# A change to a kernel

A Trainium2 kernel in Tile. Each change is traced through the code before it is run; then its result is given, and at the end why.

## The inputs

From the reference program:

~~~python
D_MODEL = 1024
BATCH = 1
SEQ = 1024
DEPTH = 1
D_FF = 2816
CONV_K = 4
CHUNK = 64
EPS = 1e-6
GDN_HEADS = 8
GDN_HEAD_DIM = 128
GDN_W = GDN_HEADS * GDN_HEAD_DIM
SSM_HEADS = 16
SSM_HEAD_DIM = 64
SSM_GROUPS = 2
SSM_STATE = 128
SSM_W = SSM_HEADS * SSM_HEAD_DIM
SSM_BC_W = 2 * SSM_GROUPS * SSM_STATE
MIX_W = GDN_W + SSM_W
IN_W = 4 * GDN_W + 2 * GDN_HEADS + 2 * SSM_W + SSM_BC_W + SSM_HEADS
DT_MIN = 0.001
DT_MAX = 0.1
A_MIN = 1.0
A_MAX = 16.0
kernel_name = "hybrid_gdn_mamba2_macaron"
_drawn_inputs = setup_inputs
def setup_inputs(seed: int = 0) -> dict:
    key = jax.random.key(seed)
    ks = jax.random.split(key, 23)
    f32 = jnp.float32
    def dense(k, shape, fan_in):
        return jax.random.normal(k, shape, f32) * (fan_in ** -0.5)
    def gain(k, shape):
        return 1.0 + 0.02 * jax.random.normal(k, shape, f32)
    def dt_bias(k, n):
        dt = jnp.exp(jax.random.uniform(k, (DEPTH, n), f32, math.log(DT_MIN), math.log(DT_MAX)))
        return dt + jnp.log(-jnp.expm1(-dt))
    def a_log(k, n):
        return jnp.log(jax.random.uniform(k, (DEPTH, n), f32, A_MIN, A_MAX))
    return {
        "x": jax.random.normal(ks[0], (BATCH, SEQ, D_MODEL), f32),
        "ffn1_norm": gain(ks[1], (DEPTH, D_MODEL)),
        "ffn1_w_gate": dense(ks[2], (DEPTH, D_MODEL, D_FF), D_MODEL),
        "ffn1_w_up": dense(ks[3], (DEPTH, D_MODEL, D_FF), D_MODEL),
        "ffn1_w_down": dense(ks[4], (DEPTH, D_FF, D_MODEL), D_FF),
        "mix_norm": gain(ks[5], (DEPTH, D_MODEL)),
        "w_in": dense(ks[6], (DEPTH, D_MODEL, IN_W), D_MODEL),
        "gdn_conv_w": dense(ks[7], (DEPTH, CONV_K, 3 * GDN_W), CONV_K),
        "gdn_a_log": a_log(ks[8], GDN_HEADS),
        "gdn_dt_bias": dt_bias(ks[9], GDN_HEADS),
        "gdn_norm_w": gain(ks[10], (DEPTH, GDN_HEAD_DIM)),
        "ssm_conv_w": dense(ks[11], (DEPTH, CONV_K, SSM_W + SSM_BC_W), CONV_K),
        "ssm_conv_b": 0.02 * jax.random.normal(ks[12], (DEPTH, SSM_W + SSM_BC_W), f32),
        "ssm_a_log": a_log(ks[13], SSM_HEADS),
        "ssm_dt_bias": dt_bias(ks[14], SSM_HEADS),
        "ssm_d": 1.0 + 0.1 * jax.random.normal(ks[15], (DEPTH, SSM_HEADS), f32),
        "ssm_norm_w": gain(ks[16], (DEPTH, SSM_W)),
        "w_out": dense(ks[17], (DEPTH, MIX_W, D_MODEL), MIX_W),
        "ffn2_norm": gain(ks[18], (DEPTH, D_MODEL)),
        "ffn2_w_gate": dense(ks[19], (DEPTH, D_MODEL, D_FF), D_MODEL),
        "ffn2_w_up": dense(ks[20], (DEPTH, D_MODEL, D_FF), D_MODEL),
        "ffn2_w_down": dense(ks[21], (DEPTH, D_FF, D_MODEL), D_FF),
        "final_norm": gain(ks[22], (D_MODEL,)),
    }
def setup_inputs(seed=0):
    import zlib
    import numpy as np
    out = dict(_drawn_inputs(seed))
    spreads = {}
    factors = {'ffn1_norm': 5.068,
     'mix_norm': 2.769,
     'gdn_norm_w': 53.665,
     'ssm_conv_b': 19.326,
     'ssm_norm_w': 119.6,
     'ffn2_norm': 28.744,
     'final_norm': 22.579,
     'ssm_d': 39.44}
    for name, (base, spread) in spreads.items():
        noise = np.random.default_rng([zlib.crc32(name.encode()), seed]).standard_normal(out[name].shape)
        drawn = base * np.exp(spread * noise) if base else spread * noise
        out[name] = jnp.asarray(drawn.astype(out[name].dtype))
    for name, factor in factors.items():
        out[name] = (out[name] * factor).astype(out[name].dtype)
    return out
~~~

## The kernel

This version passes the check below. Parts that the changes do not touch are left out, as marked.

~~~python
from contextlib import ExitStack, nullcontext
import numpy as np
import concourse.bacc as bacc
import concourse.bass as bass
import concourse.tile as tile
from concourse import bass_utils, mybir
from concourse._compat import with_exitstack
from concourse.masks import make_identity
F32 = mybir.dt.float32
F32R = mybir.dt.float32r
I32 = mybir.dt.int32
BF16 = mybir.dt.bfloat16
AF = mybir.ActivationFunctionType
ALU = mybir.AluOpType
AX = mybir.AxisListType
PSUM = bass.MemoryType.PSUM
DRAM = bass.MemoryType.DRAM
P = 128
L = 1024
D = 1024
NB = L // P
NK = D // P
D_FF = 2816
NF2 = D_FF // 256
EPS = 1e-6
GH = 8
SH = 16
NG = GH + SH
DOWN_STEPS = [(i, min(2, NF2 - i)) for i in range(0, NF2, 2)]
COL_Q, COL_K, COL_V, COL_GZ = 0, 1024, 2048, 3072
COL_BA = 4096
COL_SZ = 4112
COL_XS = 5136
COL_B = 6160
COL_C = 6416
COL_DT = 6672
NEG = -1.0e30
@with_exitstack
def kernel_body(
    ctx: ExitStack, tc: tile.TileContext,
    x, ffn1_norm, ffn1_w_gate, ffn1_w_up, ffn1_w_down, mix_norm, w_in,
    gdn_conv_w, gdn_a_log, gdn_dt_bias, gdn_norm_w,
    ssm_conv_w, ssm_conv_b, ssm_a_log, ssm_dt_bias, ssm_d, ssm_norm_w, w_out,
    ffn2_norm, ffn2_w_gate, ffn2_w_up, ffn2_w_down, final_norm, out,
):
    nc = tc.nc
    V, A, G, T = nc.vector, nc.scalar, nc.gpsimd, nc.tensor
    ps = ctx.enter_context(tc.tile_pool(name="ps", bufs=1, space=PSUM))
    dram = ctx.enter_context(tc.tile_pool(name="dram", bufs=1, space=DRAM))
    const = ctx.enter_context(tc.tile_pool(name="const", bufs=1))
    wp = ctx.enter_context(tc.tile_pool(name="wp", bufs=2))
    ha = ctx.enter_context(tc.tile_pool(name="ha", bufs=1, reuse_waits="tile"))
    PS_BUFS = {"pj": 3, "mx": 2, "sc": 2, "oo": 1}
    def psum(tag):
        return ps.tile([P, 512], F32, name="ps_" + tag, tag=tag, bufs=PS_BUFS[tag])
    x_v = x[0].rearrange("(b p) d -> p b d", p=P)
    out_v = out[0].rearrange("(b p) d -> p b d", p=P)
    x_scr = dram.tile([P, NB, D], F32, name="x_scr")
    z_scr = [dram.tile([P, L], F32, name=f"z_scr{i}") for i in range(GH)]
# ... lines 60 to 66 stand in the diff
    ident = const.tile([P, P], F32, name="ident")
    make_identity(nc, ident)
    triu = const.tile([P, P], F32, name="triu")
    G.memset(triu, 1.0)
    G.affine_select(out=triu, in_=triu, compare_op=ALU.is_ge, fill=0.0, base=0,
                    pattern=[[1, P]], channel_multiplier=-1)
    ones = const.tile([P, P], F32, name="ones")
    G.memset(ones, 1.0)
    cols = const.tile([P, 96 + 48 + 12 + 9 + 24], F32, name="cols")
    cw_g = cols[:, 0:96].rearrange("p (t c) -> p t c", t=4)
    cw_s = cols[:, 96:144].rearrange("p (t c) -> p t c", t=4)
    cb_s = cols[:, 144:156]
    nw = cols[:, 156:165]
    nrm = [cols[:, 165 + 8 * i:173 + 8 * i] for i in range(3)]
    def load_cols(pool):
        st = pool.tile([96, P], F32, name="colst", tag="q")
        st2 = pool.tile([93, P], F32, name="colst2", tag="q")
        G.dma_start(out=st, in_=gdn_conv_w[0].rearrange("t (c p) -> (t c) p", p=P))
        G.dma_start(out=st2[0:48], in_=ssm_conv_w[0].rearrange("t (c p) -> (t c) p", p=P))
        G.dma_start(out=st2[48:60], in_=ssm_conv_b[0].rearrange("(c p) -> c p", p=P))
        G.dma_start(out=st2[60:61], in_=gdn_norm_w)
        G.dma_start(out=st2[61:69], in_=ssm_norm_w[0].rearrange("(c p) -> c p", p=P))
        for i, w in enumerate((ffn1_norm, mix_norm, ffn2_norm)):
            G.dma_start(out=st2[69 + 8 * i:77 + 8 * i], in_=w[0].rearrange("(c p) -> c p", p=P))
        pc = psum("mx")
        T.transpose(pc[:, 0:96], st, ident[0:96, 0:96])
        last = T.transpose(pc[:, 96:189], st2, ident[0:93, 0:93])
        return last, V.tensor_copy(cols, pc[:, 0:189])
    def rsqrt_into(pool, y, v, tag):
        n = v.shape[1]
        V.tensor_scalar(out=y.bitcast(I32), in0=v.bitcast(I32), scalar1=-0.5,
                        scalar2=1597463007.0, op0=ALU.mult, op1=ALU.add)
        t = pool.tile([P, n], F32, name="rs_t", tag=tag)
        for _ in range(3):
            V.scalar_tensor_tensor(out=t, in0=y, scalar=-0.5, in1=v, op0=ALU.mult, op1=ALU.mult)
            V.tensor_tensor(out=t, in0=t, in1=y, op=ALU.mult)
            V.scalar_tensor_tensor(out=y, in0=t, scalar=1.5, in1=y, op0=ALU.add, op1=ALU.mult)
    def mm3(o, wh, wl, mh, ml, first, last):
        T.matmul(o, lhsT=wh, rhs=mh, start=first, stop=False)
        T.matmul(o, lhsT=wh, rhs=ml, start=False, stop=False)
        T.matmul(o, lhsT=wl, rhs=mh, start=False, stop=last)
    def wsplit(pool, st, tag):
        sh = list(st.shape)
        hi = pool.tile(sh, F32R, name="whi" + tag, tag="whi" + tag)
        lo = pool.tile(sh, F32R, name="wlo" + tag, tag="wlo" + tag)
        for j in range(2):
            if sh[1] < NK:
                n = sh[1] // 2
                sl = (slice(None), slice(j * n, (j + 1) * n))
# ... lines 116 to 120 left out
    def load_cols_w(w, c0, c1=None):
        st = wp.tile([P, NK, 256], F32, name="wst", tag="wst")
        wv = w.rearrange("(k p) c -> p k c", p=P)
        if c1 is None:
            nc.sync.dma_start(out=st, in_=wv[:, :, c0:c0 + 256])
        else:
            nc.sync.dma_start(out=st[:, :, 0:P], in_=wv[:, :, c0:c0 + P])
# ... lines 128 to 145 left out
    def normalise(half, pool, xt, tags=None, jtag=None):
# ... lines 147 to 150 left out
        for i in range(4):
# ... lines 152 to 162 left out
            xns.append(xn)
        return xns
    def normalise_pairs(pool, xt, jtag):
        junk = ha.tile([P, 2, D], BF16, name="junk2", tag=jtag)
        sums = [pool.tile([P, 2], F32, name="ss") for _ in range(2)]
# ... lines 168 to 245 left out
    A_GROUPS = ((3, 2, 1, 5), (4, 7, 6))
    def a_load(w, p):
        raw = wp.tile([P, NK, 256], F32, name="wst", tag="wst")
        nc.sync.dma_start(out=raw, in_=w.rearrange("(k p) c -> p k c", p=P)[:, :, p * 256:(p + 1) * 256])
        return raw
    def a_ops(pool, *prods):
        hi = wp.tile([P, 4, 4, P], F32R, name="ah", tag="whi")
        lo = wp.tile([P, 4, 4, P], F32R, name="al", tag="wlo")
        for i, (raw, m, ops) in enumerate(prods):
            a11, a12 = raw[:, 0:4, 0:P], raw[:, 4:8, 0:P]
            a21, a22 = raw[:, 0:4, P:2 * P], raw[:, 4:8, P:2 * P]
# ... lines 257 to 288 left out
    def gate_up_all(pool, H, w_gate, w_up, scr, raws, ops, last, work, tail, side):
# ... lines 290 to 293 left out
        def next_load():
            raws.pop(0)
            if loads:
                pn, wn = loads.pop(0)
                raws.append(a_load(wn, pn))
# ... lines 299 to 302 left out
                for st in ops:
                    prod(H, st["c12"], st, 5, False)
        s12, s21 = (wtile(True, name) for name in ("sg12", "sg21"))
        nxt = [{}]
        def gated(o, bank, j):
            if j == 0:
                return A.activation(out=o, in_=bank, func=AF.Silu)
            return V.tensor_tensor(out=o, in0=bank, in1=o, op=ALU.mult)
        with tc.issue_after(last[0].ins), tc.issue_after(last[1].ins):
            for j, st in enumerate(ops):
                q, pp = st["m3"], st["m2"]
                V.tensor_tensor(out=q, in0=q, in1=pp, op=ALU.subtract)
                V.tensor_tensor(out=pp, in0=st["c21"], in1=q, op=ALU.add)
                V.tensor_tensor(out=pp, in0=pp, in1=st["c12"], op=ALU.subtract)
                if j == 0:
                    gated(s12, st["c12"], 0)
                    silu = gated(s21, st["c21"], 0)
                    grp = a_ops(pool, *((raws[0], m, nxt[0]) for m in A_GROUPS[0]))
        with tc.issue_after(silu.ins), tc.issue_after(grp[0].ins), tc.issue_after(grp[1].ins):
            grp = a_ops(pool, *((raws[0], m, nxt[0]) for m in A_GROUPS[1]))
        next_load()
        with tc.issue_after(grp[1].ins):
            gated(s12, ops[1]["c12"], 1)
            gated(s21, ops[1]["c21"], 1)
            for st in ops:
                V.tensor_tensor(out=st["m2"], in0=st["m7"], in1=st["m2"], op=ALU.add)
                V.tensor_tensor(out=st["m6"], in0=st["m6"], in1=st["m3"], op=ALU.add)
        for st in ops:
            open_bank(H, st, "c1", 1, None, "sc")
        def first_hid(after):
            with tc.issue_after(after[1].ins):
                for j, st in enumerate(ops):
                    pp, r = st["m2"], st["m6"]
                    V.tensor_tensor(out=pp, in0=st["c1"], in1=pp, op=ALU.add)
                    V.tensor_tensor(out=r, in0=st["c1"], in1=r, op=ALU.add)
                    if j == 0:
                        A.activation(out=pp, in_=pp, func=AF.Silu)
                        A.activation(out=r, in_=r, func=AF.Silu)
                        s11, s22 = pp, r
                V.tensor_tensor(out=s11, in0=pp, in1=s11, op=ALU.mult)
                V.tensor_tensor(out=s22, in0=r, in1=s22, op=ALU.mult)
                hid_store(work, scr, 0, s12, s22, s11, s21)
        sg = None
        for i, (p, w) in enumerate(todo):
            if i < 2:
                continue
            gate = w is w_gate
            st = nxt.pop(0)
            if i + 1 < len(todo):
                nxt.append({})
            def prep(grp):
                if grp or i % 4 == 2:
                    next(side, None)
                if nxt:
                    made = a_ops(pool, *((raws[0], m, nxt[0]) for m in A_GROUPS[grp]))
                    if i == 2 and grp == 0:
                        first_hid(made)
                elif tail:
                    tail.pop(0)()
                if raws and grp == 1:
                    next_load()
            def wt(name):
                return wtile(gate, name)
            open_bank(H, st, "c12", 3, pool.tile([P, 512], F32, name="m3", tag="q"))
            open_bank(H, st, "c21", 2, wt("m2"))
            open_bank(H, st, "c11", 1, wt("m1"))
            q, pp, r = st["m3"], st["m2"], st["m1"]
            V.tensor_tensor(out=q, in0=q, in1=pp, op=ALU.subtract)
            V.tensor_tensor(out=r, in0=r, in1=q, op=ALU.add)
            prod(H, st["c12"], st, 5, False)
            prep(0)
            prod(H, st["c21"], st, 4, False)
            V.tensor_tensor(out=pp, in0=st["c21"], in1=q, op=ALU.add)
            V.tensor_tensor(out=pp, in0=pp, in1=st["c12"], op=ALU.subtract)
            if gate:
                s12, s21 = wt("sg12"), wt("sg21")
                A.activation(out=s12, in_=st["c12"], func=AF.Silu)
                A.activation(out=s21, in_=st["c21"], func=AF.Silu)
            else:
                s11, s12, s21, s22 = sg
                V.tensor_tensor(out=s12, in0=st["c12"], in1=s12, op=ALU.mult)
                V.tensor_tensor(out=s21, in0=st["c21"], in1=s21, op=ALU.mult)
            prod(H, st["c11"], st, 7, False)
            V.tensor_tensor(out=pp, in0=st["c11"], in1=pp, op=ALU.add)
            open_bank(H, st, "c22", 6, None)
            prep(1)
            V.tensor_tensor(out=r, in0=st["c22"], in1=r, op=ALU.add)
            if gate:
                A.activation(out=pp, in_=pp, func=AF.Silu)
                A.activation(out=r, in_=r, func=AF.Silu)
                sg = pp, s12, s21, r
            else:
                V.tensor_tensor(out=s11, in0=pp, in1=s11, op=ALU.mult)
                V.tensor_tensor(out=s22, in0=r, in1=s22, op=ALU.mult)
                hid_store(work, scr, p, s12, s22, s11, s21)
    HID_OPS = {1: (0, 3, ALU.add), 2: (2, 3, ALU.add), 3: (0,), 4: (3,), 5: (0, 1, ALU.add),
               6: (2, 0, ALU.subtract), 7: (1, 3, ALU.subtract)}
    W_OPS = {1: (0, 3, ALU.add), 2: (0,), 3: (1, 3, ALU.subtract), 4: (2, 0, ALU.subtract), 5: (3,),
             6: (0, 1, ALU.add), 7: (2, 3, ALU.add)}
    DOWN_ORDER = (3, 2, 5, 4, 1, 6, 7)
    BANKS_A, BANKS_B = ("pj", "pj", "pj", "oo"), ("sc", "sc", "mx", "mx")
    def hid_store(work, scr, p, *blk):
        for m in DOWN_ORDER:
            x, *y = HID_OPS[m]
            t = blk[x]
            if y:
                t = work.tile([P, 512], F32, name="hs", tag="hs", bufs=5)
                V.tensor_tensor(out=t, in0=blk[x], in1=blk[y[0]], op=y[1])
            i = p - p % 2
            nc.sync.dma_start(out=scr[m, i][:, p - i], in_=t)
    class Down:
        def __init__(self, w_down, scr, tail):
            self.tail = tail
            self.wv = w_down.rearrange("(p j r) d -> r j p d", j=2, r=P)
            self.scr = scr
            self.todo = [(m, i, n) for m in DOWN_ORDER for i, n in DOWN_STEPS]
            self.ready, self.cnt = [], 0
            self.keep = {}
            self.side = iter(())
        def block(self, m, blk, i, n, raw):
            first, tags = {0: (2, ("h3", "h4", "h5")), 3: (3, ("h0", "h1", "h2"))}.get(blk, (None, None))
            if first is None or m == 7:
                t = raw[:, 0:n]
            else:
                if m == first and i % 4 == 0:
                    self.keep[blk, i // 4] = ha.tile([P, 2, 2, 512], F32, name=f"keep{blk}", tag=tags[i // 4])
                t = self.keep[blk, i // 4][:, i % 4 // 2, 0:n]
                if m != first:
                    return t
# ... lines 432 to 438 stand in the diff
            m, i, n = self.todo.pop(0)
            c, self.cnt = self.cnt, self.cnt + 1
            raw = wp.tile([P, 2, 2, 512], F32, name="wst", tag="wst")
            x, *y = W_OPS[m]
            src = self.block(m, x, i, n, raw[:, 0])
            other = self.block(m, y[0], i, n, raw[:, 1]) if y else None
            hraw = hbp[0].tile([P, 2, 512], F32, name="hraw", tag=f"b{3 + c % 3}")
            nc.sync.dma_start(out=hraw[:, 0:n], in_=self.scr[m, i])
            if y:
                V.tensor_tensor(out=raw[:, 0, 0:n], in0=src, in1=other, op=y[1])
                src = raw[:, 0, 0:n]
            w = wp.tile([P, 2, 2, 512], F32R, name="wd", tag=("whi", "wlo")[c % 2])
            th = "b3" if self.tail > 3 and not self.todo else f"b{c % 3}"
            h = hbp[0].tile([P, 2, 2, 512], F32R, name="hid", tag=th)
            split(h[:, 0, 0:n], h[:, 1, 0:n], hraw[:, 0:n])
            self.last = split(w[:, 0, 0:n], w[:, 1, 0:n], src)
            self.ready.append((h, w, n))
    def down_all(dtmp, xt, x_src, dn, before_last, first_done, early, done):
        def temps(name, pool, tags):
            ts = [pool.tile([P, 2, 512], F32, name=name, tag=tag) for tag in tags]
            return [ts[i // 2][:, i % 2] for i in range(4)]
        def product(bank, h, w, n, i, first, last):
            bs = slice(i * P, (i + 1) * P)
            for k in range(n):
                hh, hl, wh, wl = h[:, 0, k, bs], h[:, 1, k, bs], w[:, 0, k], w[:, 1, k]
                T.matmul(bank, lhsT=hh, rhs=wh, start=first and k == 0, stop=False, skip_group_check=True)
                T.matmul(bank, lhsT=hh, rhs=wl, start=False, stop=False, skip_group_check=True)
                m = T.matmul(bank, lhsT=hl, rhs=wh, start=False, stop=last and k == n - 1, skip_group_check=True)
            return m
        def acc(o, bank, other=None, scale=0.5):
            V.scalar_tensor_tensor(out=o, in0=bank, scalar=scale, in1=o if other is None else other,
                                   op0=ALU.mult, op1=ALU.add)
        def half(ts):
            return [xt[4 - 4 * (ts // 2) + i][:, ts % 2 * 512:(ts % 2 + 1) * 512] for i in range(4)]
        x11, x12, x21, x22 = (half(ts) for ts in range(4))
        fresh = {3: "A", 2: "B", 1: "A", 6: "B"}
        cur = {}
        end = len(DOWN_STEPS) - 1
        for m in DOWN_ORDER:
            if m == 2:
                for b in range(NB):
                    nc.sync.dma_start(out=xt[b], in_=x_src[:, b])
            if m in fresh:
                cur[fresh[m]] = [psum(t) for t in (BANKS_A if fresh[m] == "A" else BANKS_B)]
            banks = cur["A" if m in (3, 5, 1, 7) else "B"]
            steps = []
            for s, (_, n) in enumerate(DOWN_STEPS):
                h, w, _ = dn.ready.pop(0)
                dn.prep()
                if m == 7 and not dn.todo and before_last:
                    before_last.pop()()
                steps.append((h, w, n, s))
                if m == 7 and end - dn.tail < s < end:
                    continue
                for i in range(4):
                    with tc.issue_after(mm.ins) if i and len(steps) > 1 else nullcontext():
                        for h, w, n, z in steps:
                            mm = product(banks[i], h, w, n, i, m in fresh and z == 0, z == end)
                    if m == 7 and s == end:
                        acc(x11[i], banks[i])
                        done(i)
                steps = []
            if m == 3:
                m3 = temps("m3", dtmp, ("m0", "m1"))
                for i in range(4):
                    A.mul(out=m3[i], in_=banks[i], mul=0.5)
            elif m == 2:
                m2 = temps("m2", ha, ("h6", "h7"))
                for i in range(4):
                    A.mul(out=m2[i], in_=banks[i], mul=0.5)
                    V.tensor_tensor(out=m3[i], in0=m3[i], in1=m2[i], op=ALU.subtract)
            elif m == 5:
                for i in range(4):
                    acc(m2[i], banks[i], m3[i], -0.5)
                    acc(x12[i], banks[i])
                    V.tensor_tensor(out=x11[i], in0=x11[i], in1=m2[i], op=ALU.add)
                    V.tensor_tensor(out=x22[i], in0=x22[i], in1=m3[i], op=ALU.add)
            elif m == 4:
                for i in range(4):
                    acc(x11[i], banks[i])
                    acc(x21[i], banks[i])
            elif m == 1:
                for i in range(4):
                    acc(x22[i], banks[i])
            elif m == 6:
                for i in range(4):
                    acc(x22[i], banks[i])
                first_done()
                for i in range(4):
                    early(i)
    win = w_in[0]
    w_seq = []
    for un in range(4):
        if un % 2 == 0:
# ... lines 533 to 540 stand in the diff
            w_ready.append(load_cols_w(win, *w_seq.pop(0)))
    def next_w():
# ... lines 543 to 556 stand in the diff
                parts = [raws.part(dt) for dt in (F32R, F32R)]
                split(*parts, src)
                for i, t in enumerate(parts):
                    nc.sync.dma_start(out=wu_scr[c][:, IN_ORDER.index(m), i], in_=t.bitcast(F32))
            def summed(x, y, op):
                t = raws.tmp.tile([P, 512], F32, name="wsum", tag="m2f")
                V.tensor_tensor(out=t, in0=x, in1=y, op=op)
                return t
            yield
            unit(1, a11)
            yield
            unit(2, a12)
            yield
            unit(4, a22)
            s1 = summed(a21, a22, ALU.add)
            yield
            unit(5, s1)
            yield
            s2 = summed(s1, a11, ALU.subtract)
            unit(6, s2)
            yield
            unit(3, summed(a12, s2, ALU.subtract))
            yield
            unit(7, summed(a11, a21, ALU.subtract))
    class RawPool:
        def __init__(self, pool, tmp, parts):
            self.pool, self.tmp, self.parts = pool, tmp, parts
        def tile(self, shape, dt, name):
            return self.pool.tile(shape, dt, name=name)
        def part(self, dt):
            if self.parts:
                return self.pool.tile([P, 512], dt, name="wunit", bufs=4)
            return self.tmp.tile([P, 512], dt, name="wunit", tag="q")
    gates_w = []
    def load_gates_w():
        gw = wp.tile([P, NK, 64], F32R, name="gw", tag="wst")
        gates_w.append(gw)
        st = wp.tile([P, NK, 32], F32, name="gst", tag="wst")
        wv = win.rearrange("(k p) c -> p k c", p=P)
        nc.sync.dma_start(out=st[:, :, 0:16], in_=wv[:, :, COL_BA:COL_BA + 16])
        nc.sync.dma_start(out=st[:, :, 16:32], in_=wv[:, :, COL_DT:COL_DT + 16])
        A.copy(out=gw[:, :, 0:32], in_=st)
        V.tensor_tensor(out=gw[:, :, 32:64], in0=st, in1=gw[:, :, 0:32].bitcast(F32), op=ALU.subtract)
    def ffn_pools(c):
        hbp[:] = [c.enter_context(tc.tile_pool(name="hb", bufs=1, reuse_waits="tile"))]
        return c.enter_context(tc.tile_pool(name="np", bufs=1, reuse_waits="tile"))
    class NormPool:
        def __init__(self, pool):
            self.pool = pool
        def tile(self, shape, dt, name, tag=None, bufs=None):
            tag = tag or name
            return self.pool.tile(shape, dt, name=name, tag=tag, bufs=bufs or (4 if tag == "q" else 2))
    def start_rest(pool, H, w_gate, w_up, raws, ops):
        def f(n):
            if n == 0:
                first_products(pool, H, ops)
            a_start(pool, raws, ops, 2 + n)
            if n == 1:
                raws[:] = [a_load(w, 1) for w in (w_gate, w_up)]
        return f
    def gate_up_phase(n, npool, H, w_gate, w_up, w_down, raws, ops, last):
        dn = Down(w_down, hid_scr[n], (2, 4)[n])
        with tc.tile_pool(name=f"work{n}", bufs=1, side="right", reuse_waits="tile") as work:
# ... lines 620 to 627 stand in the diff
        H = {}
        with tc.tile_pool(name="x1", bufs=1, side="right", reuse_waits="tile") as xp, \
                tc.tile_pool(name="keep", bufs=1, side="right", reuse_waits="tile") as kp:
            xt = blocks(xp, "xt")
            for b in range(4):
                nc.sync.dma_start(out=xt[b], in_=x_v[:, b])
            last_t, cols_in = load_cols(npool)
            raws = [a_load(ffn1_w_gate[0], 0), a_load(ffn1_w_up[0], 0)]
            for b in range(4, NB):
                nc.sync.dma_start(out=xt[b], in_=x_v[:, b])
            ops = [{}, {}]
            x0, last = normalise_pairs(npool, xt, "h6")
            with tc.issue_after(last.ins), tc.issue_after(cols_in.ins):
                a_start(npool, raws, ops, 0)
            r11, r22 = (kp.tile([P, 4, 512], F32, name=f"keepx{i}") for i in range(2))
            with tc.issue_after(last_t.ins):
                b_first(npool, x0, nrm[0], H, r11)
            x1 = normalise(1, npool, xt, jtag="h7")
            a_start(npool, raws, ops, 1)
            last = b_second(npool, x0, x1, nrm[0], H, r11, r22,
                     start_rest(npool, H, ffn1_w_gate[0], ffn1_w_up[0], raws, ops))
        dn = gate_up_phase(0, npool, H, ffn1_w_gate[0], ffn1_w_up[0], ffn1_w_down[0], raws, ops, last)
        xp = c1.enter_context(tc.tile_pool(name="x1b", bufs=1, side="right", reuse_waits="tile"))
        xt = blocks(xp, "xtb")
        h2 = []
        def norm_first():
            h2.extend(new_ht())
            for b in range(4):
                nc.sync.dma_start(out=x_scr[:, b], in_=xt[b])
            norm_ht(0, normalise(0, npool, xt), nrm[1], *h2)
        ss = const.tile([P, 8], F32, name="ss2")
        xns = []
        def square(i, dh):
            junk = npool.tile([P, 512], BF16, name="junk", tag="q")
            A.activation(out=junk, in_=xt[4 + i][:, dh * 512:(dh + 1) * 512], func=AF.Square,
                         accum_out=ss[:, 4 * dh + i:4 * dh + i + 1])
        def norm_second(i):
            square(i, 0)
            nc.sync.dma_start(out=x_scr[:, 4 + i], in_=xt[4 + i])
            if i % 2 == 0:
                return
            v = npool.tile([P, 2], F32, name="ssv")
            V.tensor_tensor(out=v, in0=ss[:, i - 1:i + 1], in1=ss[:, 3 + i:5 + i], op=ALU.add)
            V.tensor_scalar(out=v, in0=v, scalar1=1.0 / D, scalar2=EPS, op0=ALU.mult, op1=ALU.add)
            r = npool.tile([P, 2], F32, name="rstd")
            rsqrt_into(npool, r, v, "rst")
            xn = hbp[0].tile([P, 2, D], F32, name="xn", tag=("b3", "b0")[i // 2])
            A.mul(out=xn[:, 0], in_=xt[3 + i], mul=r[:, 0:1])
            V.tensor_scalar(out=xn[:, 1], in0=xt[4 + i], scalar1=r[:, 1:2], scalar2=None, op0=ALU.mult)
            xns.extend((xn[:, 0], xn[:, 1]))
            if i == 3:
                h2.append(norm_ht(1, xns, nrm[1], *h2))
# ... lines 680 to 682 left out
        with tc.tile_pool(name="dtmp0", bufs=1, reuse_waits="tile") as dtmp, \
                tc.tile_pool(name="side", bufs=1, reuse_waits="tile") as sp:
            dn.side = win_units(RawPool(sp, npool, False), range(UP_CHUNKS, len(wu_scr)))
# ... lines 686 to 688 left out
    gp = cm.enter_context(tc.tile_pool(name="gates", bufs=1, reuse_waits="tile"))
# ... lines 690 to 702 left out
    def conv_taps(pre, cw, c, dst):
        for t in range(3):
            V.scalar_tensor_tensor(out=dst, in0=pre[:, t:t + L], scalar=cw[:, t, c:c + 1], in1=dst,
                                   op0=ALU.mult, op1=ALU.add)
    def conv_silu(pool, w, j, cw, c, dst, bias=None, between=None):
        pre = gp.tile([P, 1028], F32, name="pre")
        G.memset(pre[:, 0:3], 0.0)
        for half in range(2):
# ... lines 711 to 713 left out
            A.copy(out=pre[:, 3 + half * 512:3 + (half + 1) * 512], in_=p)
            A.mul(out=dst[:, half * 512:(half + 1) * 512], in_=p, mul=cw[:, 3, c:c + 1])
        conv_taps(pre, cw, c, dst)
# ... lines 717 to 720 left out
    beta = gp.tile([P, NB, GH], F32, name="beta")
# ... lines 722 to 725 left out
    negeg = gp.tile([P, NB, GH], F32, name="negeg")
# ... lines 727 to 737 left out
    with tc.tile_pool(name="gtmp", bufs=1, side="right", reuse_waits="tile") as tp:
        bias = tp.tile([P, NG], F32, name="gbias")
        nc.sync.dma_start(out=bias[:, 0:GH], in_=gdn_dt_bias[0].partition_broadcast(P))
        nc.sync.dma_start(out=bias[:, GH:NG], in_=ssm_dt_bias[0].partition_broadcast(P))
        alog = tp.tile([P, NG], F32, name="alog")
        gw = gates_w[0]
        nc.sync.dma_start(out=alog[:, 0:GH], in_=gdn_a_log[0].partition_broadcast(P))
        nc.sync.dma_start(out=alog[:, GH:NG], in_=ssm_a_log[0].partition_broadcast(P))
# ... lines 746 to 765 left out
        e1 = tp.tile([P, NB, GH], F32, name="e1")
        A.activation(out=e1, in_=gt[:, :, 0:GH], func=AF.Exp, scale=-1.0)
# ... lines 768 to 770 left out
        V.tensor_tensor(out=av, in0=gt[:, :, GH:32],
# ... lines 772 to 788 left out
        V.tensor_copy(dtn, sp[:, :, GH:NG])
# ... lines 790 to 806 left out
        A.activation(out=negeg, in_=gc[:, :, 0:GH], func=AF.Exp)
        V.tensor_scalar(out=negeg, in0=negeg, scalar1=-1.0, scalar2=None, op0=ALU.mult)
        V.tensor_tensor(out=dxe, in0=dtn, in1=wend[:, :, GH:NG], op=ALU.mult)
# ... lines 810 to 819 left out
    def token_sums(pool, sq, dst):
# ... lines 821 to 826 left out
        scr = dram.tile([4, 256], F32, name="row_scr", bufs=2)
# ... lines 828 to 855 left out
    tt = cs_.enter_context(tc.tile_pool(name="tokens", bufs=1, side="right", reuse_waits="tile"))
    rstd_g = []
    for un in range(4):
        grp = un // 2
        if un % 2 == 0:
            if grp > 0:
                wa = next_w()
                bt = gp.tile([P, L], F32, name="bt", tag="xst", bufs=2)
                conv_silu(s1, wa, 0, cw_s, 8 + grp, bt, bias=cb_s[:, 8 + grp:9 + grp])
            ct = s1.tile([P, L], F32, name="ct")
            conv_silu(s1, wa, 1, cw_s, 10 + grp, ct, bias=cb_s[:, 10 + grp:11 + grp])
# ... lines 867 to 882 left out
        for j in range(2):
# ... lines 884 to 886 left out
            xst.append(xs_t)
# ... lines 888 to 894 left out
        for b0 in range(0, NB, 2):
# ... lines 896 to 901 left out
            for name, lst, sc in (("xdt", xdts, bc2(dtn, b0)), ("xe", xes, bc2(dxe, b0))):
# ... lines 903 to 905 left out
                lst.append(t)
        sts = [None]
        def state():
# ... lines 909 to 914 left out
            else:
                for i in range(4):
                    hh = GH + 4 * un + i
# ... lines 918 to 920 left out
            sts.append(sn)
        def decays(b):
            md = s2p.tile([P, 4, 2, P], F32, name="md", bufs=4)
            bs2 = slice(b * P, (b + 2) * P)
            nc.sync.dma_start(out=md, in_=g_scr[GH + 4 * un:GH + 4 * un + 4, bs2]
# ... lines 926 to 931 left out
            for i in range(4):
                hh = GH + 4 * un + i
# ... lines 934 to 940 left out
        for b0 in range(0, NB, 4):
# ... lines 942 to 952 left out
            def inter(n, c, *heads):
                b, py, _, cte, _ = pairs[n]
# ... lines 955 to 961 left out
            with tc.issue_after(first.ins):
                inter(1, 1, 1, 2, 3)
                inter(1, 0, 0, 1, 2, 3)
                for b, py, md, _, _ in reversed(pairs):
# ... lines 966 to 970 left out
            for b, py, *_ in pairs:
# ... lines 972 to 984 left out
        if un % 2 == 1:
            sv = const.tile([P, NB], F32, name=f"sv{grp}")
            token_sums(s1, sq, sv)
            V.tensor_scalar(out=sv, in0=sv, scalar1=1.0 / 512.0, scalar2=EPS, op0=ALU.mult, op1=ALU.add)
            rg = const.tile([P, NB], F32, name=f"rg{grp}")
            rsqrt_into(gp, rg, sv, "rst")
            rstd_g.append(rg)
    cs_.close()
    def out_load(grp):
        nat = natp.tile([P, NB, 256], F32, name="nat")
        nc.sync.dma_start(out=nat, in_=mix_scr[grp])
        zg = natp.tile([P, 2, L], F32, name="zg")
        for j in range(2):
            nc.sync.dma_start(out=zg[:, j], in_=z_scr[2 * grp + j])
# ... lines 999 to 1025 left out
    def out_start():
        out_bufs.append([ha.tile([P, 2, D], F32, name="xa", tag=f"h{i}") for i in range(4)])
        out_bufs.append([ha.tile([P, 2, L], F32R, name="mtt", tag=f"h{i + 4}") for i in range(4)])
        ready0.append(group_prep(0))
    units = []
    def unit_load(s):
        if s < 7 * len(wu_scr):
            c, i = divmod(s, 7)
            u = slots[s % 4]
            nc.sync.dma_start(out=u.bitcast(F32), in_=wu_scr[c][:, i])
            units.append((s, u))
# ... lines 1037 to 1054 left out
        unit_prod(x, 2, False)
        A.copy(out=d0[:, lo], in_=x)
        unit_prod(y, 7, False)
        z = psum("pj")
        unit_prod(z, 5, True)
        A.copy(out=d1[:, hi], in_=z)
        V.tensor_tensor(out=d1[:, hi], in0=y, in1=d1[:, hi], op=ALU.add)
        unit_prod(z, 3, False)
        V.tensor_tensor(out=d0[:, hi], in0=z, in1=d0[:, hi], op=ALU.add)
        unit_prod(y, 4, False)
        A.copy(out=d1[:, lo], in_=y)
    def conv_from(pre, c, dst):
        A.mul(out=dst, in_=pre[:, 3:3 + L], mul=cw_g[:, 3, c:c + 1])
        conv_taps(pre, cw_g, c, dst)
        A.activation(out=dst, in_=dst, func=AF.Silu)
    def first_token_tiles():
        H_IN[7] = []
        for i, tag in enumerate(("nat", "zg")):
            t = natp.tile([P, 4, 512], F32R, name="t3", tag=tag)
            nc.sync.dma_start(out=t.bitcast(F32), in_=t_scr[7][:, i])
            H_IN[7].append([t[:, k] for k in range(4)])
    def token_tile(m):
        H_IN[m] = []
        for i, tag in enumerate(("whi", "wlo")):
            t = wp.tile([P, 4, 512], F32R, name=f"t{m}", tag=tag)
            nc.sync.dma_start(out=t.bitcast(F32), in_=t_scr[m][:, i])
            H_IN[m].append([t[:, k] for k in range(4)])
    def first_units():
        for i in range(2):
            t = wp.tile([P, 2, 2, 512], F32R, name="wunits", tag="wst")
            slots.extend(t[:, j] for j in range(2))
        for s in range(4):
            unit_load(s)
    def other_token_tiles():
        for m, k0, j in ((1, 0, 0), (2, 4, 0), (3, 4, 1), (4, 0, 1)):
            H_IN[m] = [[hsl(t, k0 + k, slice(j * 512, (j + 1) * 512)) for k in range(4)] for t in (hhi, hlo)]
        for i, t in enumerate((hhi, hlo)):
            for j in range(2):
                nc.sync.dma_start(out=t[j][:, :, 512:L].bitcast(F32), in_=t_scr[4][:, i, 2 * j:2 * j + 2])
        token_tile(5)
    slots, H_IN = [], {}
    cn = ExitStack()
    natp = cn.enter_context(tc.tile_pool(name="natp", bufs=1, side="right", reuse_waits="tile"))
    first_token_tiles()
    with ExitStack() as cg:
        g1 = cg.enter_context(tc.tile_pool(name="gdn1", bufs=1, reuse_waits="tile"))
        g2 = cg.enter_context(tc.tile_pool(name="gdn2", bufs=2, reuse_waits="tile"))
        for h in range(GH):
            hl = h % 2
# ... lines 1104 to 1116 stand in the diff
                for half in (1, 0):
# ... lines 1118 to 1125 stand in the diff
                    G.memset(t[:, 0:3], 0.0)
                chunk(pre[0][:, 3:3 + L], pre[1][:, 3:3 + L])
                conv_from(pre[0], h, qt)
                conv_from(pre[1], 8 + h, kt)
                pre = gp.tile([P, 1028], F32, name="pre")
                G.memset(pre[:, 0:3], 0.0)
                zc = g1.tile([P, L], F32, name="zc", tag="zc")
                chunk(pre[:, 3:3 + L], zc)
                conv_from(pre, 16 + h, vt_)
                A.activation(out=zc, in_=zc, func=AF.Silu)
            nc.sync.dma_start(out=z_scr[h], in_=zc)
            if h == GH - 1:
                out_start()
            qe = g2.tile([P, L], F32, name="qe")
            dt = g2.tile([P, NB, P], F32, name="dt")
            nc.sync.dma_start(out=dt, in_=g_scr[h].rearrange("(b t) -> b t", b=NB).partition_broadcast(P))
            A.activation(out=qe, in_=dt.rearrange("p b t -> p (b t)"), func=AF.Exp)
            causal(dt, (NB,))
            for b in range(NB):
                A.activation(out=dt[:, b], in_=dt[:, b], func=AF.Exp, bias=ngc[:, b, h:h + 1])
            V.tensor_tensor(out=qe, in0=qe, in1=qt, op=ALU.mult)
            u = g2.tile([P, NB, P], F32, name="u")
            tk = g2.tile([P, NB], F32, name="tk")
            br2 = g2.tile([P, NB], F32, name="br2")
            for b0 in range(0, NB, 2):
                pg = psum("mx")
                b2 = slice(b0, b0 + 2)
                for i in range(2):
                    bs = slice((b0 + i) * P, (b0 + i + 1) * P)
                    T.matmul(pg[:, i * 256:i * 256 + P], lhsT=kt[:, bs], rhs=kt[:, bs], start=True, stop=True)
                    T.matmul(pg[:, i * 256 + P:(i + 1) * 256], lhsT=kt[:, bs], rhs=qt[:, bs],
                             start=True, stop=True)
                    jd = g1.tile([P, P], BF16, name="jd")
                    V.scalar_tensor_tensor(out=jd, in0=pg[:, i * 256:i * 256 + P], scalar=1.0, in1=ident,
                                           op0=ALU.mult, op1=ALU.mult,
                                           accum_out=tk[:, b0 + i:b0 + i + 1])
                V.tensor_scalar(out=tk[:, b2], in0=tk[:, b2], scalar1=EPS, scalar2=None, op0=ALU.add)
                V.reciprocal(out=br2[:, b2], in_=tk[:, b2])
                V.tensor_tensor(out=br2[:, b2], in0=br2[:, b2], in1=beta[:, b2, h], op=ALU.mult)
                for i in range(2):
                    V.scalar_tensor_tensor(out=u[:, b0 + i], in0=pg[:, i * 256:i * 256 + P],
                                           scalar=br2[:, b0 + i:b0 + i + 1], in1=dt[:, b0 + i],
                                           op0=ALU.mult, op1=ALU.mult)
                V.tensor_tensor(out=dt[:, b2],
                                in0=pg.rearrange("p (i c) -> p i c", i=2)[:, :, P:2 * P],
                                in1=dt[:, b2], op=ALU.mult)
            fs_u = dram.tile([4, NB, 32, 32], F32, name="fs_u", bufs=2)
            for j in range(4):
                js = slice(32 * j, 32 * j + 32)
# ... lines 1175 to 1186 left out
            for half in range(2):
                pt = psum("mx")
                for i in range(4):
                    b = half * 4 + i
                    T.transpose(pt[:, i * P:(i + 1) * P], vt_[:, b * P:(b + 1) * P], ident)
# ... lines 1192 to 1194 left out
            fs_x = dram.tile([4, NB, 32, 32], F32, name="fs_x", bufs=2)
# ... lines 1196 to 1304 left out
    xp2 = c2.enter_context(tc.tile_pool(name="x2", bufs=1, side="right", reuse_waits="tile"))
# ... lines 1306 to 1332 left out
    def pair_prep(n, g, ms, loaded=None):
# ... lines 1334 to 1338 left out
        ms.append(m)
# ... lines 1340 to 1396 left out
    xp2 = ctx.enter_context(tc.tile_pool(name="x2b", bufs=1, side="right", reuse_waits="tile"))
# ... lines 1398 to 1400 left out
    def finish_first():
        wrow = ha.tile([P, D], F32, name="wrow", tag="h7")
        rows.append(wrow)
# ... lines 1404 to 1407 left out
        rows.append(r)
# ... lines 1409 to 1435 left out
    with tc.tile_pool(name="dtmp1", bufs=1, reuse_waits="tile") as dtmp:
# ... lines 1437 to 1456 left out
~~~

## The check

Each version is built for the chip and then run in the instruction-level simulator with its race detector on. The run must end, and the outputs must be finite and agree with the reference within bounds. A version can fail by a data race, a semaphore race, a deadlock, NaN or inf, wrong values, a read of memory that it has not written, or a refusal by the build. The simulator fills memory that was never written with NaN and refuses most reads of bytes that still belong to an earlier tile. Tile gives a tile its slot at its first write; tiles of one tag take their slots in the order in which the code first writes them, while other ready work may be reordered; a deadlock over slots is found when the kernel is built. The race detector takes semaphore waits and drains, with what follows from them, as order. Queue order serves between TensorE's matmuls and transposes, except in the row-tile case below; on another engine it does not order a compute instruction's write after an earlier compute instruction's read, whatever the distance. It also counts as data races, when nothing orders them, two engines on one PSUM bank and 32-partition quadrant, reads included; two matmuls from different row tiles of one tiling mode into one bank and quadrant; and two Pool instructions in which different Q7 cores both read or both write the same 16 partitions, the cores being counted from each operand's start partition. A wait on an engine's compute instruction covers its earlier compute instructions. Most reads of SBUF or PSUM bytes last written under another tensor's name are refused, padding included.

## Change 1, to the kernel above

~~~diff
--- before.py
+++ after.py
@@ -60,7 +60,7 @@
     hid_scr = [{(m, i): dram.tile([P, c, 512], F32, name=f"hid_scr{n}_{m}_{i}")
                 for m in range(1, 8) for i, c in DOWN_STEPS} for n in range(2)]
     g_scr = dram.tile([NG, L], F32, name="g_scr")
-    wu_scr = [dram.tile([P, 7, 2, 512], F32, name=f"wu_scr{i}") for i in range(2 * GH - 2)]
+    wu_scr = [dram.tile([P, 7, 2, 512], F32, name=f"wu_scr{i}") for i in range(2 * (GH - 4))]
     t_scr = {m: dram.tile([P, 2, 4, 512], F32, name=f"t_scr{m}") for m in (4, 5, 6, 7)}
     mix_scr = [dram.tile([P, NB, 256], F32, name=f"mix_scr{i}") for i in range(4)]
     ssm_scr = [dram.tile([P, 2, L], F32, name=f"ssm_scr{i}") for i in range(4)]
@@ -432,7 +432,7 @@
             nc.sync.dma_start(out=t, in_=self.wv[:, blk // 2, i:i + n, blk % 2 * 512:(blk % 2 + 1) * 512])
             return t
         def prep(self):
-            for _ in range(1 + self.cnt % 2):
+            if self.cnt % 2:
                 next(self.side, None)
             if not self.todo:
                 return
@@ -533,8 +533,9 @@
             w_seq.append((COL_B + un // 2 * P, COL_C + un // 2 * P))
         w_seq.append((COL_XS + un * 256, None))
         w_seq.append((COL_SZ + un * 256, None))
-    w_seq.append((COL_Q, COL_K))
-    w_seq.append((COL_V, COL_GZ))
+    for h in range(4):
+        w_seq.append((COL_Q + h * P, COL_K + h * P))
+        w_seq.append((COL_V + h * P, COL_GZ + h * P))
     w_ready = []
     def prefetch():
         if w_seq:
@@ -543,14 +544,14 @@
         w = w_ready.pop(0)
         prefetch()
         return w
-    UP_CHUNKS = 6
+    NESTED, UP_CHUNKS = 4, 6
     IN_ORDER = (1, 6, 2, 7, 5, 3, 4)
     win_v = win.rearrange("(k p) c -> p k c", p=P)
     def win_units(raws, chunks):
         for c in chunks:
             raw = raws.tile([P, 2, NK, P], F32, name="wraw")
             for j, c0 in enumerate(((COL_Q, COL_K), (COL_V, COL_GZ))[c % 2]):
-                nc.sync.dma_start(out=raw[:, j], in_=win_v[:, :, c0 + (c // 2 + 1) * P:c0 + (c // 2 + 2) * P])
+                nc.sync.dma_start(out=raw[:, j], in_=win_v[:, :, c0 + (c // 2 + NESTED) * P:c0 + (c // 2 + NESTED + 1) * P])
             a11, a12, a21, a22 = (raw[:, j, 4 * i:4 * i + 4].rearrange("p k c -> p (k c)")
                                   for j in range(2) for i in range(2))
             def unit(m, src):
@@ -620,8 +621,6 @@
             with tc.tile_pool(name=f"side{n}", bufs=1, reuse_waits="tile") as sp:
                 side = win_units(RawPool(sp, npool, True), range(UP_CHUNKS)) if n == 0 else iter(())
                 gate_up_all(npool, H, w_gate, w_up, hid_scr[n], raws, ops, last, work, [dn.prep, dn.prep], side)
-                for _ in side:
-                    pass
         return dn
     with ExitStack() as c1:
         npool = NormPool(ffn_pools(c1))
@@ -1104,13 +1103,14 @@
             qt = gp.tile([P, L], F32, name="qt", tag="xst", bufs=2)
             kt = g2.tile([P, L], F32, name="kt", bufs=3)
             vt_ = g1.tile([P, L], F32, name="vt_")
-            if h == 0:
+            if h < NESTED:
                 wa = next_w()
                 conv_silu(g1, wa, 0, cw_g, h, qt)
                 conv_silu(g1, wa, 1, cw_g, 8 + h, kt)
                 wa = next_w()
-                first_units()
-                token_tile(6)
+                if h == NESTED - 1:
+                    first_units()
+                    token_tile(6)
                 pre = gp.tile([P, 1028], F32, name="pre")
                 G.memset(pre[:, 0:3], 0.0)
                 zc = g1.tile([P, L], F32, name="zc", tag="zc")
@@ -1118,8 +1118,9 @@
                     ts = slice(half * 512, (half + 1) * 512)
                     A.copy(out=pre[:, 3 + half * 512:3 + (half + 1) * 512], in_=proj_half(*wa, 0, half))
                     A.activation(out=zc[:, ts], in_=proj_half(*wa, 1, half), func=AF.Silu)
-                conv_from(pre, 16, vt_)
-                other_token_tiles()
+                conv_from(pre, 16 + h, vt_)
+                if h == NESTED - 1:
+                    other_token_tiles()
             else:
                 pre = [gp.tile([P, 1028], F32, name="pre"), g1.tile([P, 1028], F32, name="pre2")]
                 for t in pre:
~~~

### Trace

1. The hunks, in order.
   - `wu_scr` shrinks from `2 * GH - 2` = 14 DRAM tiles to `2 * (GH - 4)` = 8.
   - `Down.prep` steps `self.side` only when `cnt` is odd, instead of `1 + cnt % 2` times.
   - `w_seq` gets four heads of (Q,K) and (V,GZ) pairs in place of one. These load into tag `wst`.
   - `NESTED` = 4 is new, `UP_CHUNKS` stays 6, and the column base in `win_units` becomes `c // 2 + NESTED`.
   - `gate_up_phase` loses `for _ in side: pass`.
   - The GDN loop takes its direct branch for `h < NESTED`. `first_units`, `token_tile(6)` and `other_token_tiles` move to h == 3, and `conv_from(pre, 16 + h, vt_)` follows the head.

2. Sizes and indices. Heads 4..7 take the unit branch, two chunks each, so there are 8 chunks, 0..7. `unit_load` guards with `s < 7 * len(wu_scr)` = 56, and 4 heads * 2 chunks * 7 units = 56. The columns for c = 0 are head 4 (COL_Q + 512..640). For c = 7, 7//2 + 4 = 7, giving 896..1024 within its 1024-wide block. Head and chunk agree, and no index leaves its bounds.

3. `w_seq` for the direct heads. h = 0 calls `next_w` twice and gets (COL_Q, COL_K) and (COL_V, COL_GZ). h = 3 gets (384, 1408) and (2432, 3456). Each `next_w` pops one entry and prefetches one. The second call at h = 3 finds `w_seq` empty, since `prefetch` has `if w_seq:`. The eight appended entries match the eight calls, so no surplus load is left holding `wst` when `first_units` asks for two `wst` tiles.

4. Do the direct heads 1..3 still find the token operands? `other_token_tiles` overwrites `t[j][:, :, 512:L]` of `hhi` and `hlo`, and it is guarded by `h == NESTED - 1`. It stands after both `proj_half` loops of h = 3, so no later `proj_half` in the GDN loop reads the overwritten half. `token_tile(6)` takes `whi`/`wlo` slots. It comes after `next_w`, in the same relation as the old h = 0 had. Tile adds the waits for these tiles. Closed.

5. Convolution columns. `conv_silu(g1, wa, 0, cw_g, h, qt)` and `8 + h` already used h. The value column is now `16 + h`, giving 16..19, which matches `conv_from(pre, 16 + h, vt_)` in the other branch. One tile named `zc` and one `vt_` are made per head in both branches. Closed.

6. How many steps does `win_units` need? Its body is fully printed. Per chunk it issues the raw load, then yields before units 1, 2, 4, 5, 6, 3 and 7, which is 7 yields. Unit 7 of chunk c runs only in the `next` that also reaches chunk c+1's first yield. N chunks therefore need 7N + 1 calls to finish.

7. The down phase. `DOWN_STEPS` has 6 entries, (0,2)..(8,2) and (10,1), so `todo` has 7 * 6 = 42. Two `dn.prep` calls from `tail` come before `dn.side` is set, and they bring `cnt` to 2. `down_all` then makes 42 calls. `cnt` is 2..41 over the first 40, which gives 20 odd values. The last two see 42, which is even. So 20 `next` calls serve `range(6, 8)`, which needs 15. Chunks 6 and 7 are complete within the printed calls. The old figures were 42 + 20 = 62 against 57.

8. The gate/up phase. Here `side = win_units(..., range(UP_CHUNKS))` is 6 chunks and needs 43 calls. The printed stepping is
   `if grp or i % 4 == 2: next(side, None)`.
   Eleven 256-column pairs for gate and up give 22 `todo` entries. The loop skips i < 2, so i = 2..21, which is 20 trips. `prep(1)` steps every time, for 20 calls. `prep(0)` steps at i = 2, 6, 10, 14, 18, for 5 more. The total is 25.
   - First trip, i = 2: two steps, so chunk 0 is loaded and unit 1 is stored.
   - Middle trip, i = 11: one step.
   - Last trip, i = 21: one step, the 25th.

9. Can something else finish the generator? The deleted loop `for _ in side: pass` did exactly that, supplying the remaining 18 calls. `side` is local to `gate_up_phase` and is handed only to `gate_up_all`. `dn.side` is later assigned a fresh generator beginning at chunk 6. Lines 290 to 293 and 299 to 302 of `gate_up_all` are left out, and no printed line shows a call there. On the printed lines 18 steps are missing.

10. State after 25 calls. Calls 1..21 end at chunk 2's seventh yield. Call 22 stores unit 7 of chunk 2 and loads raw of chunk 3. Calls 23, 24 and 25 store units 1, 2 and 4 of chunk 3. Units 5, 6, 3 and 7 of chunk 3 are never written, and neither is any unit of chunks 4 and 5. With `IN_ORDER = (1, 6, 2, 7, 5, 3, 4)`, `wu_scr[3]` has slots 0, 2 and 6 written, while slots 1, 3, 4 and 5 are not. `wu_scr[4]` and `wu_scr[5]` have no writer at all.

11. Are those bytes read? `unit_load(s)` does `c, i = divmod(s, 7)` and then `nc.sync.dma_start(out=u.bitcast(F32), in_=wu_scr[c][:, i])`. Chunk 3 belongs to head 5 (c // 2 = 1, V and GZ columns). s = 22 reads `wu_scr[3][:, 1]`, which is unit 6 and unwritten. s = 28..41 read chunks 4 and 5 whole, for head 6. These are DMA reads of DRAM that no instruction wrote, on any schedule. NaN would follow from the matmuls later, but the read itself comes first.

12. Other effects of removing the drain. An unfinished generator leaves a `wraw` tile loaded and `s1` written but never consumed. No wait is orphaned, because Tile derives waits from accesses.

13. Weighing. The head, column and slot arithmetic is consistent, and the down phase has calls to spare. The certain fault is the side work in gate/up, which stops at 25 of 43 steps. Units of `wu_scr[3]`, `[4]` and `[5]` are then loaded without ever having been written. The forecast is a refused read of never-written memory, with NaN as the less likely label. The remaining doubt is the few left-out lines of `gate_up_all`.

Verdict before the run: it reads memory that it has not written, or goes out of bounds (chance of passing: 6 in 100).

### Result

The version produced NaN or inf.

~~~text
NonfiniteError: wu_scr3_166 has 131072 nan elements, 100%
~~~

## Trying a fix

Steps 8 to 10 found it: `side` stops at 25 of 43 calls. The message's `wu_scr3` is the first chunk left incomplete, and 131072 = 128 * 2 * 512 elements is one whole unit of it. The deleted drain `for _ in side:` must supply the other 18.

~~~diff
--- before.py
+++ after.py
@@ -622,4 +622,6 @@
                 side = win_units(RawPool(sp, npool, True), range(UP_CHUNKS)) if n == 0 else iter(())
                 gate_up_all(npool, H, w_gate, w_up, hid_scr[n], raws, ops, last, work, [dn.prep, dn.prep], side)
+                for _ in side:
+                    pass
         return dn
     with ExitStack() as c1:
~~~

The drain finishes chunks 0 to 5 inside the pools that hold their tiles, as in the passing version, with no new space. Chunks 6 and 7 need 15 calls and `prep` still gives 20, so all 56 units are written. The remaining risk is a fault hidden so far in the direct branch of heads 1 to 3, such as slot order around `next_w` and `first_units`, or an assumption in left-out lines. Chance of passing: 88 in 100.

The patched version passed the check.

The patched version passed, which confirms that the missing drain was the fault. By the printed lines the calls are now 25 + 18 = 43; the run does not show that count. It was not run on a chip. The patch cures the fault and gives up only the change's removal of the drain. The eight chunks, `NESTED` and thinner stepping in `Down.prep` stay. `UP_CHUNKS` = 3 would need 22 calls, but `range(3, 8)` needs 36 where `Down.prep` gives 20, so that place needs more steps too.

## Why change 1 failed

This generator stores its last unit after its last yield, so something must call `next` once more. The printed body of `win_units` fixes that count, and the caller must supply it before the scratch is read.

Stepping in `gate_up_all` was already short in the passing kernel. What protected these lines was the drain after it, which ran whatever was left, however few steps the loop had made.

A chip would be harmed too (not run): by the code, heads 5 and 6 would multiply with whatever those DRAM bytes held.

The trace in hindsight. The cause was right, but the predicted form of failure was not. Steps 8 to 11 decided it, by the count of calls and the list of units left without a writer.

Step 11 is right that the read comes before the matmuls, but "NaN would follow from the matmuls later" places the NaN too late: the message shows it under the scratch tensor's own name, with no matmul result named. Step 13's forecast of "a refused read of never-written memory" missed as well: the error is a `NonfiniteError`.

Step 9's doubt about the lines left out of `gate_up_all` is settled as far as they did not complete chunk 3. Step 8's 22 entries of `todo` rested on a left-out line, and step 3's prefetch depth did too.

To carry over. When a change removes or thins the calls that step a generator of side work, count the `next` calls left against yields per chunk times chunks, plus one if work follows the last yield, and check every scratch slice read later has a writer.
